# Reworked tail of the final RMS norm: last residual add split by tile, output staged and stored by token halves

A Trainium2 kernel in raw Bass, reviewed for correctness before it was run.

## The reference

~~~python
import functools
import jax, jax.numpy as jnp
from jax import lax
import numpy as np
D_MODEL = 2048
BATCH = 1
SEQ = 256
DEPTH = 2
DEC_BATCH = 1
DEC_SEQ = 64
PAST_LEN = 256
CHUNK = 64
N_A = (DEPTH + 1) // 2
N_C = DEPTH // 2
EPS = 1e-6
RET_HEADS = 8
RET_DK = 128
RET_DV = 128
RET_WIDTH = RET_HEADS * RET_DV
POOL_WINDOWS = (2, 4, 8, 16)
POOL_GROUPS = 4
POOL_WIDTH = D_MODEL // 2
POOL_GROUP_DIM = POOL_WIDTH // POOL_GROUPS
POOL_BUF = max(POOL_WINDOWS) - 1
IN_A = 2 * RET_HEADS * RET_DK + 2 * RET_WIDTH + POOL_WIDTH
ML_HEADS = 8
ML_DK = 128
ML_DV = 256
ML_QK = ML_HEADS * ML_DK
ML_V = ML_HEADS * ML_DV
ML_CONV = 4
IN_C = 2 * ML_QK + 2 * ML_V + 2 * ML_HEADS
D_FF = 5632
FFN_CONV = 3
kernel_name = 'streaming_retention_pool_mlstm_convffn'
def rms_norm(x, g):
    xf = x.astype(jnp.float32)
    y = xf * lax.rsqrt(jnp.mean(xf * xf, -1, keepdims=True) + EPS)
    return (y * g.astype(jnp.float32)).astype(x.dtype)
def head_rms(x):
    return x * lax.rsqrt(jnp.mean(x * x, -1, keepdims=True) + EPS)
def rotary(x, pos):
    half = x.shape[-1] // 2
    inv = 1.0 / (10000.0 ** jnp.linspace(0.0, 1.0, half, dtype=jnp.float32))
    ang = pos.astype(jnp.float32)[:, None] * inv[None, :]
    cos = jnp.cos(ang)[None, :, None, :]
    sin = jnp.sin(ang)[None, :, None, :]
    xf = x.astype(jnp.float32)
    x1, x2 = xf[..., :half], xf[..., half:]
    return jnp.concatenate([x1 * cos - x2 * sin, x1 * sin + x2 * cos], -1)
def causal_dwconv(ext, w, L):
    acc = ext[:, 0:L] * w[0]
    for j in range(1, w.shape[0]):
        acc = acc + ext[:, j:j + L] * w[j]
    return acc
def run_chunks(step, carry, seqs):
    L = seqs[0].shape[1]
    if L <= CHUNK:
        return step(carry, *seqs)
    n = L // CHUNK
    split = lambda a: jnp.moveaxis(a.reshape(a.shape[0], n, CHUNK, *a.shape[2:]), 1, 0)
    carry, ys = lax.scan(lambda c, xs: step(c, *xs), carry, tuple(split(a) for a in seqs))
    ys = jnp.moveaxis(ys, 0, 1)
    return carry, ys.reshape(ys.shape[0], L, *ys.shape[3:])
def retention_chunk(S, q, k, v, log_gamma):
    L = q.shape[1]
    idx = jnp.arange(L, dtype=jnp.float32)
    diff = idx[:, None] - idx[None, :]
    dec = jnp.where(diff >= 0, jnp.exp(log_gamma[:, None, None] * jnp.maximum(diff, 0.0)), 0.0)
    s = jnp.einsum('blhd,bmhd->bhlm', q, k) * dec
    intra = jnp.einsum('bhlm,bmhe->blhe', s, v)
    q_dec = jnp.exp((idx[:, None] + 1.0) * log_gamma)
    inter = jnp.einsum('blhd,bhde->blhe', q, S) * q_dec[None, :, :, None]
    k_dec = jnp.exp((L - 1.0 - idx[:, None]) * log_gamma)
    S_new = (jnp.exp(L * log_gamma)[None, :, None, None] * S
             + jnp.einsum('blhd,blhe->bhde', k * k_dec[None, :, :, None], v))
    return S_new, intra + inter
def mlstm_chunk(carry, q, k, v, ig, lf):
    C, n, m = carry
    L = q.shape[1]
    causal = jnp.tril(jnp.ones((L, L), bool))
    b = jnp.moveaxis(jnp.cumsum(lf, 1), 1, 2)
    i = jnp.moveaxis(ig, 1, 2)
    dlog = jnp.where(causal, b[..., :, None] - b[..., None, :] + i[..., None, :], -jnp.inf)
    inter_log = b + m[..., None]
    m_t = jnp.maximum(inter_log, jnp.max(dlog, -1))
    dw = jnp.exp(dlog - m_t[..., None])
    iw = jnp.exp(inter_log - m_t)
    s = jnp.einsum('blhd,bmhd->bhlm', q, k) * dw
    iw_t = jnp.moveaxis(iw, 1, 2)[..., None]
    num = jnp.einsum('bhlm,bmhe->blhe', s, v) + jnp.einsum('blhd,bhde->blhe', q, C) * iw_t
    den = jnp.sum(s, -1) + jnp.einsum('blhd,bhd->bhl', q, n) * iw
    floor = jnp.maximum(jnp.abs(den), jnp.exp(-m_t))
    h = num / jnp.moveaxis(floor, 1, 2)[..., None]
    m_L = m_t[..., -1]
    w_end = jnp.exp(b[..., -1:] - b + i - m_L[..., None])
    decay = jnp.exp(b[..., -1] + m - m_L)
    C_new = decay[..., None, None] * C + jnp.einsum('bhs,bshd,bshe->bhde', w_end, k, v)
    n_new = decay[..., None] * n + jnp.einsum('bhs,bshd->bhd', w_end, k)
    return (C_new, n_new, m_L), h
def multiscale_pool(u, buf, pos):
    Bn, L, P = u.shape
    ext = jnp.concatenate([buf.astype(u.dtype), u], 1)
    cz = jnp.concatenate([jnp.zeros((Bn, 1, P), jnp.float32), jnp.cumsum(ext.astype(jnp.float32), 1)], 1)
    cz = cz.reshape(Bn, POOL_BUF + L + 1, POOL_GROUPS, POOL_GROUP_DIM)
    end = cz[:, POOL_BUF + 1:]
    means = []
    for j, w in enumerate(POOL_WINDOWS):
        start = cz[:, POOL_BUF + 1 - w:POOL_BUF + 1 - w + L, j]
        cnt = jnp.minimum(pos + 1, w).astype(jnp.float32)[None, :, None]
        means.append((end[:, :, j] - start) / cnt)
    mean = jnp.stack(means, 2)
    pooled = mean - u.reshape(Bn, L, POOL_GROUPS, POOL_GROUP_DIM).astype(jnp.float32)
    return pooled, ext[:, -POOL_BUF:]
def retention_pool_mixer(h, pos, S0, pool_buf, w_in, w_pool, pool_scale, w_out):
    Bn, L, _ = h.shape
    proj = h @ w_in
    qw = RET_HEADS * RET_DK
    q = proj[..., :qw].reshape(Bn, L, RET_HEADS, RET_DK)
    k = proj[..., qw:2 * qw].reshape(Bn, L, RET_HEADS, RET_DK)
    v = proj[..., 2 * qw:2 * qw + RET_WIDTH].reshape(Bn, L, RET_HEADS, RET_DV).astype(jnp.float32)
    g = proj[..., 2 * qw + RET_WIDTH:2 * qw + 2 * RET_WIDTH].astype(jnp.float32)
    u = proj[..., 2 * qw + 2 * RET_WIDTH:]
    q = rotary(q, pos)
    k = rotary(k, pos) * (RET_DK ** -0.5)
    log_gamma = jnp.log1p(-(2.0 ** (-5.0 - jnp.arange(RET_HEADS, dtype=jnp.float32))))
    step = functools.partial(retention_chunk, log_gamma=log_gamma)
    S, o = run_chunks(step, S0.astype(jnp.float32), (q, k, v))
    ret = head_rms(o).reshape(Bn, L, RET_WIDTH) * jax.nn.silu(g)
    pooled, new_buf = multiscale_pool(u, pool_buf, pos)
    pool = jnp.einsum('blgc,gcd->blgd', pooled, w_pool).reshape(Bn, L, POOL_WIDTH) * pool_scale
    y = jnp.concatenate([ret.astype(h.dtype), pool.astype(h.dtype)], -1) @ w_out
    return y, S, new_buf
def mlstm_mixer(h, conv_buf, C0, n0, m0, w_in, conv_w, conv_b, b_i, b_f, norm_g, w_out):
    Bn, L, _ = h.shape
    proj = h @ w_in
    qk_pre = proj[..., :2 * ML_QK]
    v = proj[..., 2 * ML_QK:2 * ML_QK + ML_V].reshape(Bn, L, ML_HEADS, ML_DV).astype(jnp.float32)
    o = proj[..., 2 * ML_QK + ML_V:2 * ML_QK + 2 * ML_V].astype(jnp.float32)
    ig = proj[..., 2 * ML_QK + 2 * ML_V:2 * ML_QK + 2 * ML_V + ML_HEADS].astype(jnp.float32) + b_i
    fg = proj[..., 2 * ML_QK + 2 * ML_V + ML_HEADS:].astype(jnp.float32) + b_f
    ext = jnp.concatenate([conv_buf.astype(qk_pre.dtype), qk_pre], 1)
    qk = jax.nn.silu((causal_dwconv(ext, conv_w, L) + conv_b).astype(jnp.float32))
    q = qk[..., :ML_QK].reshape(Bn, L, ML_HEADS, ML_DK)
    k = qk[..., ML_QK:].reshape(Bn, L, ML_HEADS, ML_DK) * (ML_DK ** -0.5)
    lf = jax.nn.log_sigmoid(fg)
    carry0 = (C0.astype(jnp.float32), n0.astype(jnp.float32), m0.astype(jnp.float32))
    (C, n, m), hh = run_chunks(mlstm_chunk, carry0, (q, k, v, ig, lf))
    hh = head_rms(hh) * norm_g.astype(jnp.float32).reshape(ML_HEADS, ML_DV)
    y = (hh.reshape(Bn, L, ML_V) * jax.nn.sigmoid(o)).astype(h.dtype) @ w_out
    return y, C, n, m, ext[:, -(ML_CONV - 1):]
def conv_ffn(h, buf, w_up, w_gate, conv_w, conv_b, w_down):
    L = h.shape[1]
    up = h @ w_up
    gate = h @ w_gate
    ext = jnp.concatenate([buf.astype(gate.dtype), gate], 1)
    act = jax.nn.gelu(causal_dwconv(ext, conv_w, L) + conv_b)
    return (act * up) @ w_down, ext[:, -(FFN_CONV - 1):]
def trunk(x, pos, ret_S, pool_buf, ml_C, ml_n, ml_m, ml_conv, ffn_buf, p):
    o_S, o_pool, o_C, o_n, o_m, o_conv, o_ffn = [], [], [], [], [], [], []
    for l in range(DEPTH):
        h = rms_norm(x, p['norm_mix'][l])
        if l % 2 == 0:
            a = l // 2
            y, S, pb = retention_pool_mixer(h, pos, ret_S[a], pool_buf[a], p['w_in_a'][a], p['w_pool'][a],
                                            p['pool_scale'][a], p['w_out_a'][a])
            o_S.append(S)
            o_pool.append(pb)
        else:
            c = l // 2
            y, C, n, m, cb = mlstm_mixer(h, ml_conv[c], ml_C[c], ml_n[c], ml_m[c], p['w_in_c'][c],
                                         p['conv_c_w'][c], p['conv_c_b'][c], p['b_i'][c], p['b_f'][c],
                                         p['ml_norm'][c], p['w_out_c'][c])
            o_C.append(C)
            o_n.append(n)
            o_m.append(m)
            o_conv.append(cb)
        x = x + y
        y, fb = conv_ffn(rms_norm(x, p['norm_ffn'][l]), ffn_buf[l], p['w_up'][l], p['w_gate'][l],
                         p['ffn_conv_w'][l], p['ffn_conv_b'][l], p['w_down'][l])
        o_ffn.append(fb)
        x = x + y
    return (rms_norm(x, p['norm_final']), jnp.stack(o_S), jnp.stack(o_pool), jnp.stack(o_C),
            jnp.stack(o_n), jnp.stack(o_m), jnp.stack(o_conv), jnp.stack(o_ffn))
def setup_inputs(seed: int = 0) -> dict:
    key = jax.random.key(seed)
    ks = iter(jax.random.split(key, 40))
    nrm = lambda shape, scale: scale * jax.random.normal(next(ks), shape, jnp.float32)
    return {
        'x_prompt': nrm((BATCH, SEQ, D_MODEL), 1.0),
        'x_sample': nrm((DEC_BATCH, DEC_SEQ, D_MODEL), 1.0),
        'state_ret': nrm((N_A, DEC_BATCH, RET_HEADS, RET_DK, RET_DV), 0.3),
        'cache_pool': nrm((N_A, DEC_BATCH, POOL_BUF, POOL_WIDTH), 1.0),
        'state_mlstm_C': nrm((N_C, DEC_BATCH, ML_HEADS, ML_DK, ML_DV), 0.3),
        'state_mlstm_n': nrm((N_C, DEC_BATCH, ML_HEADS, ML_DK), 0.3),
        'state_mlstm_m': nrm((N_C, DEC_BATCH, ML_HEADS), 1.0),
        'cache_mlstm_conv': nrm((N_C, DEC_BATCH, ML_CONV - 1, 2 * ML_QK), 1.0),
        'cache_ffn_conv': nrm((DEPTH, DEC_BATCH, FFN_CONV - 1, D_FF), 1.0),
        'norm_mix': 1.0 + nrm((DEPTH, D_MODEL), 0.02),
        'norm_ffn': 1.0 + nrm((DEPTH, D_MODEL), 0.02),
        'norm_final': 1.0 + nrm((D_MODEL,), 0.02),
        'w_in_a': nrm((N_A, D_MODEL, IN_A), D_MODEL ** -0.5),
        'w_pool': nrm((N_A, POOL_GROUPS, POOL_GROUP_DIM, POOL_GROUP_DIM), POOL_GROUP_DIM ** -0.5),
        'pool_scale': 1.0 + nrm((N_A, POOL_WIDTH), 0.1),
        'w_out_a': nrm((N_A, RET_WIDTH + POOL_WIDTH, D_MODEL), (RET_WIDTH + POOL_WIDTH) ** -0.5),
        'w_in_c': nrm((N_C, D_MODEL, IN_C), D_MODEL ** -0.5),
        'conv_c_w': nrm((N_C, ML_CONV, 2 * ML_QK), 0.5),
        'conv_c_b': nrm((N_C, 2 * ML_QK), 0.01),
        'b_i': nrm((N_C, ML_HEADS), 0.1),
        'b_f': jnp.linspace(3.0, 6.0, ML_HEADS, dtype=jnp.float32)[None, :] + nrm((N_C, ML_HEADS), 0.1),
        'ml_norm': 1.0 + nrm((N_C, ML_V), 0.02),
        'w_out_c': nrm((N_C, ML_V, D_MODEL), ML_V ** -0.5),
        'w_up': nrm((DEPTH, D_MODEL, D_FF), D_MODEL ** -0.5),
        'w_gate': nrm((DEPTH, D_MODEL, D_FF), D_MODEL ** -0.5),
        'ffn_conv_w': nrm((DEPTH, FFN_CONV, D_FF), 0.6),
        'ffn_conv_b': nrm((DEPTH, D_FF), 0.01),
        'w_down': nrm((DEPTH, D_FF, D_MODEL), D_FF ** -0.5),
    }
def reference(x_prompt, x_sample, state_ret, cache_pool, state_mlstm_C, state_mlstm_n, state_mlstm_m,
              cache_mlstm_conv, cache_ffn_conv, norm_mix, norm_ffn, norm_final, w_in_a, w_pool, pool_scale,
              w_out_a, w_in_c, conv_c_w, conv_c_b, b_i, b_f, ml_norm, w_out_c, w_up, w_gate, ffn_conv_w,
              ffn_conv_b, w_down):
    p = dict(norm_mix=norm_mix, norm_ffn=norm_ffn, norm_final=norm_final, w_in_a=w_in_a, w_pool=w_pool,
             pool_scale=pool_scale, w_out_a=w_out_a, w_in_c=w_in_c, conv_c_w=conv_c_w, conv_c_b=conv_c_b,
             b_i=b_i, b_f=b_f, ml_norm=ml_norm, w_out_c=w_out_c, w_up=w_up, w_gate=w_gate,
             ffn_conv_w=ffn_conv_w, ffn_conv_b=ffn_conv_b, w_down=w_down)
    f32 = jnp.float32
    B0, T0 = x_prompt.shape[0], x_prompt.shape[1]
    dt = x_prompt.dtype
    pos_p = jnp.arange(T0, dtype=jnp.int32)
    (y_prompt, p_ret, p_pool, p_C, p_n, p_m, p_conv, p_ffn) = trunk(
        x_prompt, pos_p,
        jnp.zeros((N_A, B0, RET_HEADS, RET_DK, RET_DV), f32),
        jnp.zeros((N_A, B0, POOL_BUF, POOL_WIDTH), dt),
        jnp.zeros((N_C, B0, ML_HEADS, ML_DK, ML_DV), f32),
        jnp.zeros((N_C, B0, ML_HEADS, ML_DK), f32),
        jnp.zeros((N_C, B0, ML_HEADS), f32),
        jnp.zeros((N_C, B0, ML_CONV - 1, 2 * ML_QK), dt),
        jnp.zeros((DEPTH, B0, FFN_CONV - 1, D_FF), dt), p)
    pos_s = PAST_LEN + jnp.arange(x_sample.shape[1], dtype=jnp.int32)
    (y_sample, s_ret, s_pool, s_C, s_n, s_m, s_conv, s_ffn) = trunk(
        x_sample, pos_s, state_ret, cache_pool, state_mlstm_C, state_mlstm_n, state_mlstm_m,
        cache_mlstm_conv, cache_ffn_conv, p)
    return (y_prompt, y_sample, p_ret, p_pool, p_C, p_n, p_m, p_conv, p_ffn,
            s_ret, s_pool, s_C, s_n, s_m, s_conv, s_ffn)
_drawn_inputs = setup_inputs
def setup_inputs(seed=0):
    import zlib
    import numpy as np
    out = dict(_drawn_inputs(seed))
    spreads = {}
    factors = {'norm_final': 2.91, 'ml_norm': 7.11, 'ffn_conv_b': 7.157}
    for name, (base, spread) in spreads.items():
        noise = np.random.default_rng([zlib.crc32(name.encode()), seed]).standard_normal(out[name].shape)
        drawn = base * np.exp(spread * noise) if base else spread * noise
        out[name] = __import__('jax').numpy.asarray(drawn.astype(out[name].dtype))
    for name, factor in factors.items():
        out[name] = (out[name] * factor).astype(out[name].dtype)
    return out
~~~

## The kernel before

This version passed the check below.

Parts that the change does not touch are left out, as marked.

~~~python
from contextlib import ExitStack, contextmanager
import numpy as np
import concourse.bass as bass
from concourse import mybir
F32 = mybir.dt.float32
F32R = mybir.dt.float32r
ALU = mybir.AluOpType
ACT = mybir.ActivationFunctionType
P = 128
D_MODEL, SEQ, DEC_SEQ, PAST_LEN = 2048, 256, 64, 256
T = SEQ + DEC_SEQ
HEADS, DK = 8, 128
RET_DV, ML_DV = 128, 256
POOL_WIDTH, POOL_GROUPS, POOL_BUF = 1024, 4, 15
ML_CONV, FFN_CONV = 4, 3
D_FF, EPS = 5632, 1e-6
KT = D_MODEL // P
FT = D_FF // P
BLOCKS = (16, 16, 12)
RING = 4
UK, UM = 4, 2
UW = UK * UM * P
AHEAD = RING - 1
U_HEADS = 0
U_POOL = U_HEADS + HEADS * 8
U_OUTA = U_POOL + POOL_GROUPS * 4
U_FFN0 = U_OUTA + KT // UM * 4
FFN_UNITS = FT // UM * 8 + KT // UM * FT // UK
U_ML = U_FFN0 + FFN_UNITS
U_GATES = U_ML + 4
GATE_UNITS = 2
U_OUTC = U_ML + GATE_UNITS + HEADS * 12
U_FFN1 = U_OUTC + KT // UM * 4
UNITS = U_FFN1 + FFN_UNITS
PR_HEADS = 0
PR_POOL = PR_HEADS + HEADS * 2
PR_OUTA = PR_POOL + POOL_GROUPS
PR_FFN0 = PR_OUTA + KT // UM
FFN_PAIRS = FT + len(BLOCKS) * KT // UM
PR_ML = PR_FFN0 + FFN_PAIRS
PR_OUTC = PR_ML + HEADS * 3
PR_FFN1 = PR_OUTC + KT // UM
PR_END = PR_FFN1 + FFN_PAIRS
# ... lines 44 to 51 left out
COL = Layout()
# ... lines 53 to 58 left out
CON = Layout()
# ... lines 60 to 62 left out
RET_TABLE = SEQ + DEC_SEQ
# ... lines 64 to 99 left out
def trunk_kernel(nc, x_in, weights, w_pool_in, cols_in, consts_in, ret_tables_in, ret_state_in, ml_state_in,
                 y_out, ret_out, pool_out, c_out, m_out, conv_out, ffn_out, m_scratch):
    with ExitStack() as ctx:
        def sb(name, width, dt=F32, parts=P):
            return ctx.enter_context(nc.sbuf_tensor(name, [parts, width], dt))
        def sem(name):
            return ctx.enter_context(nc.semaphore(name))
        x = sb("x", KT * T)
        a_hi, a_lo = sb("a_hi", KT * T, F32R), sb("a_lo", KT * T, F32R)
        b_hi, b_lo = sb("b_hi", KT * T, F32R), sb("b_lo", KT * T, F32R)
        raw = sb("raw", RING * UW)
        w_hi, w_lo = sb("w_hi", RING * UW, F32R), sb("w_lo", RING * UW, F32R)
        cols = sb("cols", COL.width)
        con = sb("con", CON.width)
        rt = sb("rt", T)
        sq_sum, sq_one = sb("sq_sum", T), sb("sq_one", T)
        std = sb("std", T)
        ffn_rows = sb("ffn_rows", 2 * FT * 4)
        WORK = 11400
        work = sb("work", WORK)
        used = [0]
        def piece(width, restart=False):
            if restart:
                used[0] = 0
            at = used[0]
            used[0] += width
            assert used[0] <= WORK, used
            return work[:, at:at + width]
        EXT = POOL_BUF + SEQ + POOL_BUF + DEC_SEQ
        SC = SEQ + P + DEC_SEQ
        w_pool = piece(2048, restart=True)
        sin_r = piece(T)
        ret_table, ret_s0 = piece(RET_TABLE), piece(RET_DV)
        heads_only = used[0]
        first_sq = work[:, heads_only + 6 * T:heads_only + 6 * T + 16 * T]
        q_t, k_pad, q_swap, k_swap, cos_r = (piece(w) for w in (T, 3 * P, T, T, T))
        v_pad, z_g, tanh_g, gate = (piece(w) for w in (3 * P, T, T, T))
# ... lines 137 to 147 left out
        QE = 3 + SEQ + 3 + DEC_SEQ
        QW = QE - 3
        TP = 3 * P
        QP = SEQ + 3 + P
        VW = ML_DV + 1
# ... lines 153 to 160 left out
        m_b = piece(TP)
        late_x, dw = piece(4 * P), piece(4 * P)
        sm_t = dw
        iw_b, q_iw = piece(DEC_SEQ), piece(P)
        kw_tok = piece(TP)
        vm_pad, vm_tok = piece(2 * TP), piece(3 * VW)
        c_in, c_new = piece(VW), piece(2 * VW)
        o_z = piece(2 * T)
        floor_, floor_sq, m_std, m_rs = (piece(3) for _ in range(4))
        GE = 2 + SEQ + 2 + DEC_SEQ
        GW = GE - 2
        g_ext = piece(2 * GE, restart=True)
        g_conv, g_act = piece(2 * GW), piece(2 * GW)
        up = piece(2 * T)
        sq_last, z = piece(2 * T), piece(KT * T)
        def two(ap, width=T):
            return ap.rearrange("p (m t) -> p m t", m=2)
        def tile(ap, t):
            return ap[:, bass.ds(t * T, T)]
        def tiles(ap, t):
            return ap[:, bass.ds(t * T, 2 * T)]
        def col(name, i=0, at=0):
            return cols[:, bass.ds(i + (COL[name] + at), 1)]
        ident, ones = con[:, CON["ident"]:CON["ident"] + P], con[:, CON["ones"]:CON["ones"] + P]
        eps, eps4 = con[:, CON["eps"]:CON["eps"] + 1], con[:, CON["eps4"]:CON["eps4"] + 1]
        late = con[:, CON["late"]:CON["late"] + SEQ]
        def blocks(ap, width):
            return ap.rearrange("p (n t) -> p n t", n=3)[:, :, 0:width]
        gb = ctx.enter_context(nc.psum_tensor("gb", [P, 4, 512], F32))
        ab = ctx.enter_context(nc.psum_tensor("ab", [P, 4, 512], F32))
        def bank(b, m):
            return gb[:, 2 * b + m, 0:T]
        def banks(b):
            return gb[:, 2 * b:2 * b + 2, 0:T]
        def both(ap):
            return ap.unsqueeze(1).to_broadcast([P, 2, T])
        def sems(text):
            return [sem(name) for name in text.split()]
        raw_loaded = [sem(f"raw_loaded{s}") for s in range(RING)]
        x_loaded = [sem(f"x_loaded{n}") for n in range(5)]
        mix_loaded, cols_loaded, con_loaded, w_pool_loaded, ret_table_loaded, ret_s0_loaded, c_loaded = sems(
            "mix_loaded cols_loaded con_loaded w_pool_loaded ret_table_loaded ret_s0_loaded c_loaded")
        ret_stored, c_stored, y_stored, rows_stored = sems("ret_stored c_stored y_stored rows_stored")
        hi_ready, lo_ready, unit_used, pair_taken = sems("hi_ready lo_ready unit_used pair_taken")
        a_hi_ready, a_ready, sq_done, pool_step = sems("a_hi_ready a_ready sq_done pool_step")
        norm_sum, norm_std, rt_ready = sems("norm_sum norm_std rt_ready")
        first_squares, first_sum, last_squares, z_ready = sems("first_squares first_sum last_squares z_ready")
        dve_step, = sems("dve_step")
        qk_raw, qk_ready, ret_intra, v_tok_ready, ret_state, mix_ready = sems(
            "qk_raw qk_ready ret_intra v_tok_ready ret_state mix_ready")
        ret_scores, v_turned, ret_summed, ret_sq_sum = sems("ret_scores v_turned ret_summed ret_sq_sum")
        gate_tanh, ret_sq, ret_std, mix_hi = sems("gate_tanh ret_sq ret_std mix_hi")
        b_ready, = sems("b_ready")
        pooled_ready, pool_summed, pool_hi = sems("pooled_ready pool_summed pool_hi")
        conv_ready, up_ready, f_ready, gelu_ready, up_hi = sems("conv_ready up_ready f_ready gelu_ready up_hi")
        gates_dve, gates_act, gates_turned, gates_tok = sems(
            "gates_dve gates_act gates_turned gates_tok")
        rows_in_dram, m_loaded = sems("rows_in_dram m_loaded")
        qk_conv, qk_tanh_ready, qk_silu, late_ready, iw_ready, dw_ready, ml_intra, vm_tok_ready = sems(
            "qk_conv qk_tanh_ready qk_silu late_ready iw_ready dw_ready ml_intra vm_tok_ready")
        ml_scores, vm_turned, ml_summed, num_sq_ready, ml_state, ml_var, ml_std, ml_rs = sems(
            "ml_scores vm_turned ml_summed num_sq_ready ml_state ml_var ml_std ml_rs")
        h_ready, h_turned, o_tanh_ready, ml_y, ml_y_hi, ml_b_ready = sems(
# ... lines 224 to 234 left out
        def _(sp):
# ... lines 236 to 259 left out
            load_x(4, 12, 4)
            sp.dma_start(con[:], consts_in).then_inc(con_loaded, 16)
            sp.dma_start(cols[:, KT:], cols_in[:, KT:]).then_inc(cols_loaded, 16)
            sp.dma_start(ret_table, ret_tables_in[0]).then_inc(ret_table_loaded, 16)
# ... lines 264 to 288 left out
            def load_m(h):
                sp.dma_start(m_b, m_scratch[bass.ds(h, 1)].to_broadcast([P, TP])).then_inc(m_loaded, 16)
            def ml_load(h, j, i=None):
                load(Unit(U_ML + GATE_UNITS + 12 + j) if i is None else Unit(U_ML + GATE_UNITS + 24 + j, i, 12))
# ... lines 293 to 303 left out
            for j in range(12):
                ml_load(1, j)
            with sp.Fori(0, HEADS - 2) as i:
                for j in range(12):
                    ml_load(i + 2, j, i)
            loads(U_OUTC, 12)
            sp.wait_ge(ml_state, HEADS)
            sp.dma_start(c_out[HEADS - 1], c_new).then_inc(c_stored, 16)
            sp.dma_start(conv_out, conv_rows).then_inc(rows_stored, 16)
            sp.dma_start(m_out, g_m[0:HEADS, 0:2]).then_inc(rows_stored, 16)
            loads(U_OUTC + 12, UNITS - U_OUTC - 12)
            sp.wait_ge(f_ready, FT)
            sp.dma_start(ffn_out, ffn_rows[:]).then_inc(rows_stored, 16)
            for g in range(4):
                sp.wait_ge(y_ready, g + 1)
                sp.dma_start(y_out[:, g * 4 * T:(g + 1) * 4 * T], z[:, g * 4 * T:(g + 1) * 4 * T])\
                    .then_inc(y_stored, 16)
            sp.wait_ge(ret_stored, 16 * HEADS)
            sp.wait_ge(c_stored, 16 * HEADS)
            sp.wait_ge(rows_stored, 16 * 4)
            sp.wait_ge(y_stored, 16 * 4)
        @block.gpsimd
        def _(pool):
            step = Count(pool_step)
            def add_square(t, sem_, at):
                pool.wait_ge(pool_step, step.value())
                pool.wait_ge(sem_, at)
                pool.wait_ge(cols_loaded, 16)
                step.inc(nc.gpsimd.tensor_tensor(sq_one[:], tile(x, t), tile(x, t), ALU.mult))
                pool.wait_ge(pool_step, step.value())
                step.inc(nc.gpsimd.tensor_tensor(sq_sum[:], sq_sum[:], sq_one[:], ALU.add))
            def squares(norm, pair, pairs=KT // 2):
                if norm > 1:
                    pool.wait_ge(norm_sum, norm)
                step.inc(nc.gpsimd.memset(sq_sum[:], 0.0))
                with counted(pool, pairs, [(step, 4)]) as i:
                    for m in range(2):
                        add_square(i * 2 + m, pair_taken, i + (pair + 1))
                pool.wait_ge(pool_step, step.value())
                nc.gpsimd.tensor_copy(sq_one[:, 0:1], sq_sum[:, 0:1]).then_inc(sq_done, 1)
            squares(1, PR_OUTA)
            squares(2, PR_ML - KT // 2)
# ... lines 346 to 348 left out
        def _(pe):
            def unit(u, kg, groups, hi, lo, b, taken=None, outs=UM):
                pe.wait_ge(lo_ready, u.number(1))
                if kg == 0 and taken is not None:
                    pe.wait_ge(pair_taken, taken)
                for m in range(outs):
                    for k in range(UK):
                        at = u.slot * UW + (k * outs + m) * P
                        t = (kg * UK + k) * T
                        for n, (w, v) in enumerate(((w_hi, hi), (w_hi, lo), (w_lo, hi))):
                            last = nc.tensor.matmul(bank(b, m), w[:, at:at + P], v[:, t:t + T],
                                                    start=kg == k == n == 0,
                                                    stop=kg == groups - 1 and k == UK - 1 and n == 2)
                last.then_inc(unit_used, 1)
            def small(out, lhs, rhs, start=True, stop=True):
                return nc.tensor.matmul(out, lhs, rhs, start=start, stop=stop)
            def first_norm():
                pe.wait_ge(con_loaded, 16)
                pe.wait_ge(first_sum, 1)
                small(ab[:, 0, 0:T], ones, first_sq[:, 0:T]).then_inc(norm_sum, 1)
            def norm(k, more=((con_loaded, 16),)):
                pe.wait_ge(sq_done, k)
                pe.wait_ge(*more[0])
                parts = [sq_sum[:], *more[1:]]
                for n, part in enumerate(parts):
                    last = small(ab[:, 0, 0:T], ones, part, start=n == 0, stop=n == len(parts) - 1)
                last.then_inc(norm_sum, 1)
            def turn(out, src, width, parts=P):
                return nc.tensor.transpose(out, src, ident[0:parts, 0:parts])
            def ret_scores_of(h):
                pe.wait_ge(qk_ready, h + 1)
                for n in range(3):
                    turn(ab[:, 0, n * P:(n + 1) * P], k_pad[:, n * P:(n + 1) * P], P)
                small(ab[:, 2, 0:SEQ], k_t[:, 0:P], q_t[:, 0:SEQ])
                small(ab[:, 2, SEQ:SEQ + P], k_t[:, P:SEQ], q_t[:, P:SEQ])
                small(ab[:, 2, SEQ + P:SC], k_pad[:, SEQ:3 * P], q_t[:, SEQ:T]).then_inc(ret_scores, 1)
            def ret_turn_v(h):
                pe.wait_ge(pair_taken, h * 2 + 2)
                for n in range(3):
                    last = turn(ab[:, 1, n * P:(n + 1) * P], v_pad[:, n * P:(n + 1) * P], P)
                last.then_inc(v_turned, 1)
            def ret_sums(h):
# ... lines 391 to 401 left out
            def ret_square_sum(h):
                pe.wait_ge(ret_sq, h + 1)
                small(ab[:, 1, 0:T], ones, o_sq).then_inc(ret_sq_sum, 1)
            def pool_product(j):
                pe.wait_ge(pooled_ready, j + 1)
# ... lines 407 to 519 left out
            def ml_scores_of(h):
# ... lines 521 to 526 left out
                small(ab[:, 2, SEQ:TP], k[:, P:SEQ], q[:, P:SEQ])
                small(ab[:, 2, TP:4 * P], k[:, s:s + P], q[:, s:s + P]).then_inc(ml_scores, 1)
            def ml_turn_v(h):
                pe.wait_ge(pair_taken, h * 3 + (PR_ML + 2))
                for e in range(2):
                    for n in range(3):
# ... lines 533 to 536 left out
            def ml_sums(h):
# ... lines 538 to 549 left out
                small(ab[:, 0, VW:VW + P], k2, v2[:, 0:P])
                small(ab[:, 1, VW:2 * VW - P], k2, v2[:, P:VW]).then_inc(ml_summed, 1)
            def ml_turn_h(h):
                pe.wait_ge(h_ready, h + 1)
# ... lines 554 to 588 left out
                if j == 3:
                    ml_turn_h(0)
            with pe.Fori(0, HEADS // 2 - 1) as i:
                for d in range(2):
                    for j in range(12):
                        ml_head(i * 2 + (2 + d), j, Unit(U_ML + GATE_UNITS + 24 + 12 * d + j, i, 24), d)
                        if j == 0:
                            ml_turn_h(i * 2 + (1 + d))
            def after_c(kg):
                if kg == 0:
                    ml_turn_h(HEADS - 1)
            def before_c(kg):
                pe.wait_ge(ml_b_ready, 2 * kg + 2)
            out_pairs(U_OUTC, PR_OUTC, after_c, before_c)
            ffn(U_FFN1, PR_FFN1, 3, 24, FT // 2)
            norm(4, ((last_squares, 1), sq_last[:, 0:T], sq_last[:, T:2 * T]))
        @block.scalar
        def _(act):
            def split(u):
                if not u.exists:
                    return
                act.wait_ge(raw_loaded[u.slot], u.turn(16, 16))
                if u.i is not None or u.first >= RING:
                    act.wait_ge(unit_used, u.number(1 - RING))
                at = u.slot * UW
                nc.scalar.activation(w_hi[:, at:at + UW], raw[:, at:at + UW], ACT.Copy).then_inc(hi_ready, 1)
            def a_upper(p, weight, sem_, at):
                act.wait_ge(sem_, at)
                act.wait_ge(mix_loaded if weight == "mix0" else cols_loaded, 16)
                for m in range(2):
                    last = nc.scalar.activation(tile(a_hi, p * 2 + m), tile(x, p * 2 + m), ACT.Copy,
                                                scale=col(weight, p * 2, m))
                last.then_inc(a_hi_ready, 1)
            def norm(k):
                act.wait_ge(norm_sum, k + 1)
                nc.scalar.activation(std[:], ab[:, 0, 0:T], ACT.Sqrt, scale=1.0 / D_MODEL, bias=eps)\
                    .then_inc(norm_std, 1)
            def ret_gate(h):
                act.wait_ge(pair_taken, h * 2 + 2)
                nc.scalar.activation(tanh_g, z_g, ACT.Tanh, scale=0.5).then_inc(gate_tanh, 1)
            def ret_squares(h):
                act.wait_ge(ret_summed, h + 1)
                nc.scalar.activation(mix, ab[:, 3, 0:T], ACT.Copy)
                nc.scalar.activation(o_sq, ab[:, 3, 0:T], ACT.Square).then_inc(ret_sq, 1)
            def ret_std_of(h):
                act.wait_ge(ret_sq_sum, h + 1)
                nc.scalar.activation(o_std, ab[:, 1, 0:T], ACT.Sqrt, scale=4.0 / RET_DV, bias=eps4)\
                    .then_inc(ret_std, 1)
            def ret_mix(h):
                act.wait_ge(mix_ready, h + 1)
                act.wait_ge(cols_loaded, 16)
                nc.scalar.activation(tile(b_hi, h), mix, ACT.Copy).then_inc(mix_hi, 1)
            def ret_tail(h, j):
                if j == 1:
# ... lines 643 to 656 left out
            for q in range(4):
# ... lines 658 to 661 left out
                nc.scalar.activation(first_sq[:, q * 4 * T:(q + 1) * 4 * T], x[:, q * 4 * T:(q + 1) * 4 * T],
                                     ACT.Square).then_inc(first_squares, 1)
            for u in range(8, 8 + AHEAD):
                split(Unit(u))
            for j in range(8):
                split(Unit(8 + AHEAD + j))
                if j == 0:
                    act.wait_ge(con_loaded, 16)
                    norm(0)
                if j == 2:
# ... lines 672 to 694 left out
                        if kg == 1:
                            a_upper(i, weight, pair_taken, i + (pair0 + 1))
            def extra_a(kg):
                if kg == 2:
                    pool_upper(3)
            out_pairs(U_OUTA, PR_OUTA, "ffn0", extra_a)
            def ffn_gelu(g):
                act.wait_ge(conv_ready, g + 1)
                nc.scalar.activation(g_act, g_conv, ACT.Gelu_apprx_tanh).then_inc(gelu_ready, 1)
            def ffn_upper(g, t):
                act.wait_ge(up_ready, g + 1)
                act.wait_ge(cols_loaded, 16)
                nc.scalar.activation(tiles(b_hi, t), up, ACT.Copy).then_inc(up_hi, 1)
            def z_of(p):
                for m in range(2):
                    last = nc.scalar.activation(tile(z, p * 2 + m), tile(x, p * 2 + m), ACT.Copy,
                                                scale=col("final", p * 2, m))
                last.then_inc(z_ready, 1)
            def ffn(unit0, pair0, k_norm, g0, weight, next_weight):
                for b, (f, k, u0, p0, down_u, down_p) in enumerate(ffn_blocks(unit0, pair0)):
                    g = g0 + f // 2
                    for j in range(8):
                        split(Unit(u0 + AHEAD + j))
                        if j == 1 and b == 0:
                            a_upper(KT // UM - 1, weight, pair_taken, p0)
                        if j == 2 and b == 0:
                            norm(k_norm)
                        if j == 6:
                            ffn_gelu(g)
                    with act.Fori(0, k // 2 - 1) as i:
                        for j in range(8):
# ... lines 726 to 741 left out
                    else:
                        for p in range(1, KT // UM):
                            for kg in range(groups):
# ... lines 745 to 747 left out
                                elif kg == 1:
                                    act.wait_ge(pair_taken, down_p + p)
                                    z_of(p - 1)
            ffn(U_FFN0, PR_FFN0, 1, 0, "ffn0", "mix1")
# ... lines 752 to 768 left out
            def qk_tanh_of(h):
                act.wait_ge(qk_conv, h + 1)
                nc.scalar.activation(two(qk_tanh, QW), qk, ACT.Tanh, scale=0.5).then_inc(qk_tanh_ready, 1)
            def ml_weights(h):
                act.wait_ge(late_ready, h + 1)
# ... lines 774 to 776 left out
            def ml_squares(h):
                act.wait_ge(ml_summed, h + 1)
                nc.scalar.activation(blocks(num_sq, ML_DV), ab[:, 0:3, 0:ML_DV], ACT.Square).then_inc(num_sq_ready, 1)
            def ml_std_of(h):
                act.wait_ge(ml_var, h + 1)
                nc.scalar.activation(m_std, m_std, ACT.Sqrt, scale=4.0).then_inc(ml_std, 1)
            def ml_h(h):
                act.wait_ge(ml_rs, h + 1)
# ... lines 785 to 788 left out
            def o_tanh_of(h):
                act.wait_ge(pair_taken, h * 3 + (PR_ML + 3))
                nc.scalar.activation(o_tanh, o_z, ACT.Tanh, scale=0.5).then_inc(o_tanh_ready, 1)
            def ml_upper(h):
# ... lines 793 to 829 left out
                    ml_squares(0)
                if j == 2:
                    ml_std_of(0)
                if j == 3:
                    ml_h(0)
                if j == 5:
                    ml_upper(0)
                ml_steps(1, j)
            with act.Fori(0, HEADS - 2) as i:
                for j in range(12):
                    split(Unit(U_ML + AHEAD + GATE_UNITS + 24 + j, i, 12))
                    ml_tail(i + 1, j)
                    ml_steps(i + 2, j)
            out_pairs(U_OUTC, PR_OUTC, "ffn1", lambda kg: ml_tail(HEADS - 1, kg))
            ffn(U_FFN1, PR_FFN1, 3, FT // 2, "ffn1", None)
            act.wait_ge(pair_taken, PR_END)
            nc.scalar.activation(sq_last, tiles(x, KT - 2), ACT.Square).then_inc(last_squares, 1)
            z_of(KT // UM - 1)
            norm(4)
        @block.vector
        def _(dve):
            step = Count(dve_step)
            V = nc.vector
            def own():
                dve.wait_ge(dve_step, step.value())
            def split(u):
                if not u.exists:
                    return
                dve.wait_ge(hi_ready, u.number(1))
                at = u.slot * UW
                if u.i is None and U_GATES <= u.first < U_GATES + GATE_UNITS:
                    r, w = (v[:, at:at + UW].rearrange("p (k c) -> p k c", k=2 * UK)[:, :, P // 2:P] for v in (raw, w_hi))
# ... lines 862 to 865 left out
            def a_lower(p, weight, ready):
# ... lines 867 to 871 left out
                last.then_inc(a_ready, 1)
            def norm(k):
                dve.wait_ge(norm_std, k + 1)
                V.reciprocal(rt[:], std[:]).then_inc(rt_ready, 1)
                dve.wait_ge(rt_ready, k + 1)
            def used(u_last):
                dve.wait_ge(unit_used, u_last)
            def add_to_x(p, b, units, taken):
                used(units)
                V.tensor_tensor(two(tiles(x, p * 2)), banks(b), two(tiles(x, p * 2)), ALU.add)\
                    .then_inc(pair_taken, 1)
                dve.wait_ge(pair_taken, taken)
            half = slice(0, P // 2), slice(P // 2, P)
            def ret_rotated(h, units, cos, sin):
                used(units)
                for dst, swap, m in ((q_t, q_swap, 0), (k_t, k_swap, 1)):
                    V.tensor_tensor(dst, bank(0, m), cos, ALU.mult)
                    V.tensor_tensor(swap[half[0], :], bank(0, m)[half[1], :], sin[half[1], :], ALU.mult)
                    last = V.tensor_tensor(swap[half[1], :], bank(0, m)[half[0], :], sin[half[0], :], ALU.mult)
                last.then_inc(pair_taken, 1)
                dve.wait_ge(pair_taken, h * 2 + 1)
            def ret_qk(h, units):
                ret_rotated(h, units, cos_r, sin_r)
# ... lines 895 to 901 left out
            def first_qk_scaled():
                dve.wait_ge(qk_raw, 1)
                V.tensor_tensor(q_t, q_t, rt[:], ALU.mult)
                V.tensor_tensor(k_t, k_t, rt[:], ALU.mult).then_inc(qk_ready, 1)
                dve.wait_ge(qk_ready, 1)
            def ret_weigh(h):
# ... lines 908 to 917 left out
            def ret_tail(h, j, stored=True):
                if j == 0:
                    used(h * 8 + 8)
                    V.tensor_tensor(v_t, bank(1, 0), rt[:], ALU.mult)
                    V.tensor_tensor(z_g, bank(1, 1), rt[:], ALU.mult).then_inc(pair_taken, 1)
                if j == 2:
                    dve.wait_ge(gate_tanh, h + 1)
                    dve.wait_ge(pair_taken, h * 2 + 2)
                    V.scalar_tensor_tensor(gate, tanh_g, 1.0, z_g, ALU.add, ALU.mult)
                    dve.wait_ge(v_turned, h + 1)
# ... lines 928 to 948 left out
            def pool_steps(j, units):
# ... lines 950 to 962 left out
                V.tensor_tensor(ext[:, :, s0:EXT], src[:, :, SEQ:T], both(rt[:])[:, :, SEQ:T], ALU.mult)\
                    .then_inc(pair_taken, 1)
                dve.wait_ge(pair_taken, taken)
                rows = pool_rows[:, 4 * j * POOL_BUF:4 * (j + 1) * POOL_BUF]\
                    .rearrange("p (m g t) -> p m g t", m=2, g=2)
# ... lines 968 to 987 left out
            def pool_lower(j):
                dve.wait_ge(pool_hi, j + 1)
                for m in range(2):
                    t = HEADS + 2 * j + m
                    V.scalar_tensor_tensor(tile(b_lo, t), ab[:, 2 + m, 0:T], col("pool_scale", 0, 2 * (POOL_GROUPS - 1 - j) + m),
                                           tile(b_hi, t).bitcast(F32), ALU.mult, ALU.subtract).then_inc(b_ready, 1)
            dve.wait_ge(mix_loaded, 16)
            V.memset(k_pad[:, T:3 * P], 0.0)
# ... lines 996 to 1000 left out
            split(Unit(8))
            dve.wait_ge(first_squares, 4)
            w = 8 * T
            step.inc(V.tensor_tensor(first_sq[:, 0:w], first_sq[:, 0:w], first_sq[:, w:2 * w], ALU.add))
            own()
            split(Unit(9))
            dve.wait_ge(con_loaded, 16)
            first_qk()
            for w in (4 * T, 2 * T):
                step.inc(V.tensor_tensor(first_sq[:, 0:w], first_sq[:, 0:w], first_sq[:, w:2 * w], ALU.add))
                own()
            V.tensor_tensor(first_sq[:, 0:T], first_sq[:, 0:T], first_sq[:, T:2 * T], ALU.add).then_inc(first_sum, 1)
            split(Unit(10))
            for j in range(8):
# ... lines 1015 to 1078 left out
            def ffn_conv(layer, t, g, units, taken):
# ... lines 1080 to 1086 left out
                V.tensor_tensor(ext[:, :, s0:GE], banks(0)[:, :, SEQ:T], both(rt[:])[:, :, SEQ:T], ALU.mult)\
                    .then_inc(pair_taken, 1)
                dve.wait_ge(pair_taken, taken)
                rows = ffn_rows[:, bass.ds(t * 4 + layer * FT * 4, 8)].rearrange("p (m g t) -> p m g t", m=2, g=2)
                for n in range(FFN_CONV):
# ... lines 1092 to 1106 left out
            def ffn_up(g, units, taken):
                used(units)
                V.tensor_tensor(two(up), banks(1), both(rt[:]), ALU.mult).then_inc(pair_taken, 1)
                dve.wait_ge(pair_taken, taken)
                dve.wait_ge(gelu_ready, g + 1)
                act_ = two(g_act, GW)
# ... lines 1113 to 1115 left out
            def ffn_lower(g, t):
                dve.wait_ge(up_hi, g + 1)
                V.tensor_tensor(tiles(b_lo, t), up, tiles(b_hi, t).bitcast(F32), ALU.subtract).then_inc(f_ready, 1)
            def ffn(layer, unit0, pair0, k_norm, g0, weight, next_weight, a_base):
                V.memset(two(g_ext, GE)[:, :, 0:2], 0.0)
# ... lines 1121 to 1171 left out
            C_S = 0.25 * DK ** -0.5
# ... lines 1173 to 1224 left out
            def ml_qk(h, units, b):
# ... lines 1226 to 1231 left out
                V.tensor_tensor(ext[:, :, s0:QE], banks(b)[:, :, SEQ:T], both(rt[:])[:, :, SEQ:T], ALU.mult)\
                    .then_inc(pair_taken, 1)
                dve.wait_ge(pair_taken, h * 3 + (PR_ML + 1))
                rows = conv_rows[:, bass.ds(h * 12, 12)].rearrange("p (m g t) -> p m g t", m=2, g=2)
                for n in range(ML_CONV):
# ... lines 1237 to 1252 left out
            def ml_silu(h):
                dve.wait_ge(qk_conv, h + 1)
                dve.wait_ge(qk_tanh_ready, h + 1)
                V.scalar_tensor_tensor(qk, two(qk_tanh, QW), 1.0, qk, ALU.add, ALU.mult).then_inc(qk_silu, 1)
            def gate_of(n, h, at=0):
                return g_tok[:, bass.ds(h + (n * P + at), 1)]
# ... lines 1259 to 1273 left out
            def ml_v(h, units, b):
                used(units)
                V.tensor_tensor(two(vm_pad, TP)[:, :, 0:T], banks(b), both(rt[:]), ALU.mult).then_inc(pair_taken, 1)
            def ml_v_tok(h):
                dve.wait_ge(vm_turned, h + 1)
# ... lines 1279 to 1305 left out
            def ml_rs_of(h):
                dve.wait_ge(ml_std, h + 1)
                V.reciprocal(m_rs, m_std).then_inc(ml_rs, 1)
            def ml_o(h, units, b):
                used(units)
                V.tensor_tensor(two(o_z), banks(b), both(rt[:]), ALU.mult).then_inc(pair_taken, 1)
            def ml_gate(h):
                dve.wait_ge(o_tanh_ready, h + 1)
# ... lines 1314 to 1389 left out
            with counted(dve, HEADS // 2 - 1, [(step, 16)]) as i:
                for d in range(2):
                    first = i * 24 + (U_ML + GATE_UNITS + 24 + 12 * d)
                    for j in range(12):
                        split(Unit(U_ML + AHEAD + GATE_UNITS + 24 + 12 * d + j, i, 24))
                        if j == 0:
                            ml_o(i * 2 + (1 + d), first, 1 - d)
                        ml_tail(i * 2 + (1 + d), j)
                        ml_steps(i * 2 + (2 + d), j, first, d)
            def extra_c(kg):
                if kg == 0:
                    ml_o(HEADS - 1, U_OUTC, 1)
                ml_tail(HEADS - 1, kg)
            out_pairs(U_OUTC, PR_OUTC, "ffn1", 24, lambda kg: None, extra_c)
            ffn(1, U_FFN1, PR_FFN1, 3, FT // 2, "ffn1", None, 32)
            add_to_x(KT // UM - 1, 1, UNITS, PR_END)
            norm(4)
            dve.wait_ge(z_ready, KT // UM)
            for q in range(4):
                y = z[:, q * 4 * T:(q + 1) * 4 * T].rearrange("p (k t) -> p k t", k=4)
                V.tensor_tensor(y, y, rt[:].unsqueeze(1).to_broadcast([P, 4, T]), ALU.mult).then_inc(y_ready, 1)
    return nc
def shape_constants():
    pos = np.arange(T, dtype=np.float32)
    assert PAST_LEN == SEQ
    inv = (1.0 / (np.float32(10000.0) ** np.linspace(0.0, 1.0, DK // 2, dtype=np.float32))).astype(np.float32)
    ang = (pos[:, None] * inv[None, :]).astype(np.float32).astype(np.float64).T
    lg = np.log1p(-(2.0 ** (-5.0 - np.arange(HEADS, dtype=np.float64))))
    con = np.zeros((P, CON.width), np.float32)
    def put(name, value, rows=P):
        at, width = CON.at[name]
        con[0:rows, at:at + width] = np.asarray(value).reshape(rows, width)
    put("cos", np.concatenate([np.cos(ang)] * 2))
    put("sin", np.concatenate([np.sin(ang), -np.sin(ang)]))
    s, t = np.arange(P)[:, None], np.arange(SEQ)[None, :]
    put("late", np.where(t >= s, 0.0, 1e4))
# ... lines 1426 to 1432 left out
    put("gamma_l", np.tile(np.exp(DEC_SEQ * lg), (P, 1)))
    fix = np.stack([(2 << j) / np.minimum(np.arange(16) + 1, 2 << j) for j in range(POOL_GROUPS)])
    put("pool_fix", np.tile(fix.reshape(1, -1), (P, 1)))
# ... lines 1436 to 1445 left out
def kernel(**inputs):
# ... lines 1447 to 1511 left out
    ml_state = np.concatenate([a["state_mlstm_C"][0, 0], a["state_mlstm_n"][0, 0][:, :, None]], 2)
    con, tables = shape_constants()
    nc = bacc.Bacc("TRN2", target_bir_lowering=False, num_devices=1)
    arrays, args = {}, []
    for name, v in (("x", x), ("weights", weights), ("w_pool", w_pool), ("cols", cols), ("consts", con),
                    ("ret_tables", tables), ("ret_state", a["state_ret"][0, 0]), ("ml_state", ml_state)):
        arrays[f"in_{name}"] = np.ascontiguousarray(v)
        args.append(nc.dram_tensor(f"in_{name}", v.shape, F32, kind="ExternalInput").ap())
    for name, shape in (("y", (P, KT * T)), ("ret", (HEADS, P, 2 * RET_DV)), ("pool", (P, 16 * POOL_BUF)),
                        ("c", (HEADS, P, 2 * ML_DV + 2)), ("m", (HEADS, 2)), ("conv", (P, 16 * 6)),
                        ("ffn", (P, 2 * FT * 4))):
        args.append(nc.dram_tensor(f"out_{name}", shape, F32, kind="ExternalOutput").ap())
    args.append(nc.dram_tensor("m_scratch", (HEADS, 3 * P), F32, kind="Internal").ap())
    trunk_kernel(nc, *args)
    got = run_bass_kernel_spmd(nc, [arrays], core_ids=[0]).results[0]
    y = got["out_y"].reshape(P, KT, T).transpose(2, 1, 0).reshape(T, D_MODEL)
    ret = got["out_ret"].reshape(HEADS, P, 2, RET_DV)
    pool = got["out_pool"].reshape(P, 8, 2, POOL_BUF)
    c = got["out_c"]
    conv = got["out_conv"].reshape(P, HEADS, 2, 2, 3)
    ffn = got["out_ffn"].reshape(P, 2, FT, 2, 2)
    out = [y[None, :SEQ], y[None, SEQ:]]
    for g in range(2):
        out += [ret[None, None, :, :, g],
                pool[:, :, g].transpose(2, 1, 0).reshape(1, 1, POOL_BUF, POOL_WIDTH),
                c[None, None, :, :, g * (ML_DV + 1):g * (ML_DV + 1) + ML_DV],
                c[None, None, :, :, g * (ML_DV + 1) + ML_DV],
                got["out_m"][:, g].reshape(1, 1, HEADS),
                conv[:, :, :, g].transpose(3, 2, 1, 0).reshape(1, 1, 3, 2 * HEADS * DK),
                ffn[:, :, :, g].transpose(1, 3, 2, 0).reshape(2, 1, 2, D_FF)]
    return tuple(np.ascontiguousarray(v) for v in out)
~~~

## The change

The change shortens the serial chain after the last matmul. The last residual add is issued one tile at a time, so that squaring on ScalarE and the sum-of-squares matmuls on TensorE start earlier. The Sqrt table is loaded ahead of its use. The staging buffer `z` is laid out as two token halves, so that VectorE can invert, scale and hand over the first 160 tokens before it inverts the second 160. The host unpacks `out_y` in the new order.

~~~diff
--- before.py
+++ after.py
@@ -117,8 +117,9 @@
         ffn_rows = sb("ffn_rows", 2 * FT * 4)
         WORK = 11400
         work = sb("work", WORK)
         used = [0]
+        HALF = T // 2
         def piece(width, restart=False):
             if restart:
                 used[0] = 0
             at = used[0]
@@ -172,8 +173,12 @@
         g_ext = piece(2 * GE, restart=True)
         g_conv, g_act = piece(2 * GW), piece(2 * GW)
         up = piece(2 * T)
         sq_last, z = piece(2 * T), piece(KT * T)
+        def y_piece(ap, g):
+            return ap[:, g * KT // 2 * HALF:(g + 1) * KT // 2 * HALF]
+        def z_tile(t):
+            return z.rearrange("p (h k t) -> p h k t", h=2, k=KT)[:, :, t, :]
         def two(ap, width=T):
             return ap.rearrange("p (m t) -> p m t", m=2)
         def tile(ap, t):
             return ap[:, bass.ds(t * T, T)]
@@ -203,9 +208,10 @@
         ret_stored, c_stored, y_stored, rows_stored = sems("ret_stored c_stored y_stored rows_stored")
         hi_ready, lo_ready, unit_used, pair_taken = sems("hi_ready lo_ready unit_used pair_taken")
         a_hi_ready, a_ready, sq_done, pool_step = sems("a_hi_ready a_ready sq_done pool_step")
         norm_sum, norm_std, rt_ready = sems("norm_sum norm_std rt_ready")
-        first_squares, first_sum, last_squares, z_ready = sems("first_squares first_sum last_squares z_ready")
+        first_squares, first_sum, last_added, last_squares, z_ready, rt_half = sems(
+            "first_squares first_sum last_added last_squares z_ready rt_half")
         dve_step, = sems("dve_step")
         qk_raw, qk_ready, ret_intra, v_tok_ready, ret_state, mix_ready = sems(
             "qk_raw qk_ready ret_intra v_tok_ready ret_state mix_ready")
         ret_scores, v_turned, ret_summed, ret_sq_sum = sems("ret_scores v_turned ret_summed ret_sq_sum")
@@ -315,10 +321,9 @@
             sp.wait_ge(f_ready, FT)
             sp.dma_start(ffn_out, ffn_rows[:]).then_inc(rows_stored, 16)
             for g in range(4):
                 sp.wait_ge(y_ready, g + 1)
-                sp.dma_start(y_out[:, g * 4 * T:(g + 1) * 4 * T], z[:, g * 4 * T:(g + 1) * 4 * T])\
-                    .then_inc(y_stored, 16)
+                sp.dma_start(y_piece(y_out, g), y_piece(z, g)).then_inc(y_stored, 16)
             sp.wait_ge(ret_stored, 16 * HEADS)
             sp.wait_ge(c_stored, 16 * HEADS)
             sp.wait_ge(rows_stored, 16 * 4)
             sp.wait_ge(y_stored, 16 * 4)
@@ -365,15 +370,11 @@
             def first_norm():
                 pe.wait_ge(con_loaded, 16)
                 pe.wait_ge(first_sum, 1)
                 small(ab[:, 0, 0:T], ones, first_sq[:, 0:T]).then_inc(norm_sum, 1)
-            def norm(k, more=((con_loaded, 16),)):
+            def norm(k):
                 pe.wait_ge(sq_done, k)
-                pe.wait_ge(*more[0])
-                parts = [sq_sum[:], *more[1:]]
-                for n, part in enumerate(parts):
-                    last = small(ab[:, 0, 0:T], ones, part, start=n == 0, stop=n == len(parts) - 1)
-                last.then_inc(norm_sum, 1)
+                small(ab[:, 0, 0:T], ones, sq_sum[:]).then_inc(norm_sum, 1)
             def turn(out, src, width, parts=P):
                 return nc.tensor.transpose(out, src, ident[0:parts, 0:parts])
             def ret_scores_of(h):
                 pe.wait_ge(qk_ready, h + 1)
@@ -600,9 +601,14 @@
             def before_c(kg):
                 pe.wait_ge(ml_b_ready, 2 * kg + 2)
             out_pairs(U_OUTC, PR_OUTC, after_c, before_c)
             ffn(U_FFN1, PR_FFN1, 3, 24, FT // 2)
-            norm(4, ((last_squares, 1), sq_last[:, 0:T], sq_last[:, T:2 * T]))
+            pe.wait_ge(sq_done, 4)
+            small(ab[:, 0, 0:T], ones, sq_sum[:], stop=False)
+            for m in range(2):
+                pe.wait_ge(last_squares, m + 1)
+                last = small(ab[:, 0, 0:T], ones, sq_last[:, m * T:(m + 1) * T], start=False, stop=m == 1)
+            last.then_inc(norm_sum, 1)
         @block.scalar
         def _(act):
             def split(u):
                 if not u.exists:
@@ -706,9 +712,9 @@
                 act.wait_ge(cols_loaded, 16)
                 nc.scalar.activation(tiles(b_hi, t), up, ACT.Copy).then_inc(up_hi, 1)
             def z_of(p):
                 for m in range(2):
-                    last = nc.scalar.activation(tile(z, p * 2 + m), tile(x, p * 2 + m), ACT.Copy,
+                    last = nc.scalar.activation(z_tile(p * 2 + m), two(tile(x, p * 2 + m), HALF), ACT.Copy,
                                                 scale=col("final", p * 2, m))
                 last.then_inc(z_ready, 1)
             def ffn(unit0, pair0, k_norm, g0, weight, next_weight):
                 for b, (f, k, u0, p0, down_u, down_p) in enumerate(ffn_blocks(unit0, pair0)):
@@ -841,10 +847,13 @@
                     ml_tail(i + 1, j)
                     ml_steps(i + 2, j)
             out_pairs(U_OUTC, PR_OUTC, "ffn1", lambda kg: ml_tail(HEADS - 1, kg))
             ffn(U_FFN1, PR_FFN1, 3, FT // 2, "ffn1", None)
-            act.wait_ge(pair_taken, PR_END)
-            nc.scalar.activation(sq_last, tiles(x, KT - 2), ACT.Square).then_inc(last_squares, 1)
+            nc.scalar.preload_act_table(ACT.Sqrt)
+            for m in range(2):
+                act.wait_ge(last_added, m + 1)
+                nc.scalar.activation(sq_last[:, m * T:(m + 1) * T], tile(x, KT - 2 + m), ACT.Square)\
+                    .then_inc(last_squares, 1)
             z_of(KT // UM - 1)
             norm(4)
         @block.vector
         def _(dve):
@@ -1401,14 +1410,22 @@
                     ml_o(HEADS - 1, U_OUTC, 1)
                 ml_tail(HEADS - 1, kg)
             out_pairs(U_OUTC, PR_OUTC, "ffn1", 24, lambda kg: None, extra_c)
             ffn(1, U_FFN1, PR_FFN1, 3, FT // 2, "ffn1", None, 32)
-            add_to_x(KT // UM - 1, 1, UNITS, PR_END)
-            norm(4)
+            used(UNITS)
+            for m in range(2):
+                t = KT - 2 + m
+                V.tensor_tensor(tile(x, t), bank(1, m), tile(x, t), ALU.add).then_inc(last_added, 1)
+            dve.wait_ge(norm_std, 5)
             dve.wait_ge(z_ready, KT // UM)
-            for q in range(4):
-                y = z[:, q * 4 * T:(q + 1) * 4 * T].rearrange("p (k t) -> p k t", k=4)
-                V.tensor_tensor(y, y, rt[:].unsqueeze(1).to_broadcast([P, 4, T]), ALU.mult).then_inc(y_ready, 1)
+            for tokens in range(2):
+                at = slice(tokens * HALF, (tokens + 1) * HALF)
+                V.reciprocal(rt[:, at], std[:, at]).then_inc(rt_half, 1)
+                dve.wait_ge(rt_half, tokens + 1)
+                for half in range(2):
+                    y = y_piece(z, 2 * tokens + half).rearrange("p (k t) -> p k t", k=KT // 2)
+                    V.tensor_tensor(y, y, rt[:, at].unsqueeze(1).to_broadcast([P, KT // 2, HALF]), ALU.mult)\
+                        .then_inc(y_ready, 1)
     return nc
 def shape_constants():
     pos = np.arange(T, dtype=np.float32)
     assert PAST_LEN == SEQ
@@ -1523,9 +1540,9 @@
         args.append(nc.dram_tensor(f"out_{name}", shape, F32, kind="ExternalOutput").ap())
     args.append(nc.dram_tensor("m_scratch", (HEADS, 3 * P), F32, kind="Internal").ap())
     trunk_kernel(nc, *args)
     got = run_bass_kernel_spmd(nc, [arrays], core_ids=[0]).results[0]
-    y = got["out_y"].reshape(P, KT, T).transpose(2, 1, 0).reshape(T, D_MODEL)
+    y = got["out_y"].reshape(P, 2, KT, T // 2).transpose(1, 3, 2, 0).reshape(T, D_MODEL)
     ret = got["out_ret"].reshape(HEADS, P, 2, RET_DV)
     pool = got["out_pool"].reshape(P, 8, 2, POOL_BUF)
     c = got["out_c"]
     conv = got["out_conv"].reshape(P, HEADS, 2, 2, 3)
~~~

## The check

The check is the build for the chip, then a run in the instruction-level simulator with its race detector on. The run must end, and the outputs must be finite and agree with the reference within bounds. The ways it can end:

A. it passes
B. a data race: two accesses to the same memory (SBUF, PSUM or DRAM) that nothing orders, a PSUM bank conflict among them
C. a semaphore race: a wait that different increments can meet, or an increment or clear that is not ordered with a wait and can change what the wait sees
D. deadlock or hang: instructions wait on each other for ever, whether the build finds the cycle, the simulator stops, or the run times out
E. NaN or inf turns up in an output or on the way
F. wrong values: finite, but they differ from the reference by more than the check allows
G. a read of memory that was never written or still holds another tile's data, or an access out of bounds
H. the build refuses the kernel: no space, an operand or instruction that the hardware rules do not allow, or a check of the builder such as low-precision accumulation
I. the chip stops the program with an error

## The review, before the run

**Layout of z.** `HALF` is 160 and `KT` is 16. `g * KT // 2 * HALF` parses as `((g*16)//2)*160`, which is 1280g, so the four pieces cover 0..5120 exactly.
- `z_tile(t)` gives [P, 2, 160] at h·2560 + t·160. The input `two(tile(x, …), HALF)` has the same shape.
- Piece `2 * tokens + half` starts at tokens·2560 + half·1280. That is k = 0..7 or 8..15 of one token half, viewed as [P, 8, 160] against `rt[:, at]` broadcast to that shape.
- SP sends the same pieces in order 0..3, and `y_ready` rises in that order.
- The host's `reshape(P, 2, KT, T // 2).transpose(1, 3, 2, 0)` gives (h, t, k, p), so tokens and features fall in the right order.

**Last add.** `used(UNITS)` covers every matmul before VectorE reads `bank(1, m)`, the same two banks that `add_to_x(…, 1, …)` read. `last_added` reaches 1, then 2. ScalarE waits `m + 1` before each Square and has seen both values before `z_of(KT // UM - 1)`.

`pair_taken` now stops at PR_END − 1. The visible wait for PR_END on ScalarE is gone. `sq_last` carries the last pair, so GpSimd's fourth `squares` should need only seven pairs. That call is among the omitted lines.

**PSUM bank of the norm.** The first matmul into `ab[:, 0, 0:T]` now runs after `sq_done` 4 alone, before any `last_squares`. The risk is overwriting the bank while ScalarE's `norm(3)` still reads it.
- That read raises `norm_std` to 4, and VectorE waits for it before the FFN's `pair_taken` increments.
- GpSimd's squares and TensorE's later FFN pairs both wait on `pair_taken`, so the read is ordered first.
- Start is set on the first matmul only and stop on the third. Nothing else uses this bank meanwhile, so the open group is safe.

`sq_sum` is complete at `sq_done` 4. Each half of `sq_last` is read after `last_squares` m+1.

**Dropped wait.** TensorE's `norm` no longer waits for `con_loaded`. `first_norm` waits for it earlier on the same queue.

**std and rt.**
- ScalarE rewrites `std` after `last_added`, which follows VectorE's earlier reads.
- VectorE waits `norm_std` 5 (norms 0 to 4) and `z_ready` 8.
- Each half reciprocal is followed by `dve.wait_ge(rt_half, tokens + 1)`, so the multiply never reads a stale `rt`. The second reciprocal touches columns the first multiplies do not read.

**Reuse of work.** `sq_last` and `z` keep their addresses. `z_of` now spreads each tile over both halves, but every z write still waits for down-projection pairs of the last FFN block. The mLSTM reads by the compute engines are ordered before that. Stores of `c_new` and the row buffers could matter only if they overlap `z`. The old code also filled most of `z` during this block, so their protection should be unchanged, though the omitted lines hide the offsets.

**Python scope.** `for half in range(2)` rebinds the tuple that `ret_rotated` closes over, but only after its last call. `used` in the vector body is the local function. Six semaphore names match six targets. `z_of` receives Python integers, so `z_tile` indexes statically.

**Numerics.** The operations and sum order are unchanged, apart from splitting the adds and squares by tile and the reciprocal by token half, and regrouping the multiplies. Square and Copy are filler functions in every table set according to the Trainium skill's page "ScalarE: Activation LUTs", so the early Sqrt load does not disturb them.

**Least trusted place:** `nc.scalar.preload_act_table(ACT.Sqrt)`. Nothing shown confirms that the builder offers this call in this form. If it does not, the build stops there. The hidden `squares(4, …)` call comes second.

Chances: A 87%, B 3%, C 1%, D 2%, E 0.5%, F 1.5%, G 1%, H 3.5%, I 0.5%.

Forecast: A

## The result

The version passed the check. It also gave the right result on a Trainium2 chip.

## Which parts matter

Each of these was run through the same check:

- the change without its part at lines 319 to 375 (from `sp.dma_start(y_out[:, g * 4 * T:(g + 1) * 4 * T], z[:, g * 4 * T:(g + `) of the kernel before: passed the check
- the change without its part at lines 1405 to 1527 (from `add_to_x(KT // UM - 1, 1, UNITS, PR_END)`) of the kernel before: deadlocked ("DeadlockException: Deadlock detected! / simulate(): machine quiescent with 19 timeline(s) still parked — deadlock: /   core 0 I-10855: parked on SemWait { wait: SyncWait { sync_type: semaphore, id: 133, ant_name: Some("last_added"), wait_mode: sem_ge_imm, wait_value: Some(1), wait_reg: None }, receive_overhead_ns: 8 }")

## Why

**Every new wait has its increment.** ScalarE's tail waits `act.wait_ge(last_added, m + 1)` for 1 and 2. VectorE raises it twice with `V.tensor_tensor(tile(x, t), bank(1, m), tile(x, t), ALU.add).then_inc(last_added, 1)`, after `used(UNITS)`, so the matmul results are complete.

The run without lines 1405 to 1527 shows what this pairing carries. In that version ScalarE still waits for `last_added` 1 before its first Square. The old VectorE tail does its add first, raises only `pair_taken`, and then waits in `norm(4)` for `norm_std` 5. ScalarE's `norm(4)`, which would raise that, stands after the blocked Square. TensorE cannot finish the sum either, because it waits for `last_squares` 1. Nothing holds `last_added` back in a cycle; no instruction increments it. The simulator names exactly that wait: `last_added`, `wait_value: Some(1)`.

The converse loss is `pair_taken`, which now ends at PR_END − 1. The full version ended, so no wait for PR_END remained.

**The partial sum in PSUM.** TensorE opens the group with `small(ab[:, 0, 0:T], ones, sq_sum[:], stop=False)` after `sq_done` 4. It then waits `pe.wait_ge(last_squares, m + 1)` before each half of `sq_last`. Only the first matmul has `start`, and only `m == 1` has `stop`, so the other two add to the sum. On the chip, a second `start` would overwrite the earlier parts, giving finite but wrong values. A wait fixed at 1 would leave the read of the second half unordered with its Square. Neither slip was run.

**std and rt.** ScalarE writes `std` after `norm_sum` reaches 5, which follows both `last_squares` and therefore both adds on VectorE. The adds follow VectorE's earlier reads of `std`. VectorE waits `dve.wait_ge(norm_std, 5)`, which counts norms 0 to 4. Each half of `rt` is written by a reciprocal and guarded by `dve.wait_ge(rt_half, tokens + 1)` before the multiplies read it. The Trainium skill's page "VectorE: DVE Perf Modes" says that the engine's own drain does not make such a read safe. Removing that wait was not run.

**The layout of z.** `z_tile(t)` places tile t at h·2560 + t·160. `y_piece(z, g)` covers columns 1280g to 1280(g + 1). A piece is thus eight tiles of one token half, which fits `rt[:, at]`. The host's `reshape(P, 2, KT, T // 2).transpose(1, 3, 2, 0)` undoes the same order. Changing only one side would permute finite values. This was not run: the run that put the old unpacking back deadlocked before any output was compared.

VectorE multiplies only after `dve.wait_ge(z_ready, KT // UM)`, so all eight pairs are in place. Each multiply then raises `y_ready` in the order in which SP stores.

**What does not carry the result.** The run without lines 319 to 375 passed. The old slice `g * 4 * T` is also 1280g, so the stores move the same columns either way. The old TensorE `norm`, called with its default, does the same matmul with one extra wait for `con_loaded`. The full version passes without that wait; `first_norm` makes it earlier on the same queue.

**Not settled.** The TensorE and VectorE bodies that place `norm(3)` inside the FFN and the fourth call of `squares` lie in omitted lines. Their order is supported by the passing run, not by printed code. No run isolates `nc.scalar.preload_act_table(ACT.Sqrt)`; the build accepted it and the values are right. No timing is shown.

## On a chip

The version also gave the right result on a Trainium2 chip, so the result itself closes this for that run. Nothing shown says whether the simulator checks that the right activation table is active at each ScalarE instruction: the skill page "ScalarE: Activation LUTs" says a function missing from the active set raises no fault and writes wrong values, and that a pass of the compiler back end normally prevents this by putting a load before every activation that needs one. That concerns the early Sqrt load, followed here by Square and Copy, which the page lists or describes as fillers found in every set only in part: it names copy and other cheap functions, and Square is inferred.

## The review in hindsight

The forecast was right. The deciding step was the count "`last_added` reaches 1, then 2. ScalarE waits `m + 1` before each Square", together with the remark that `pair_taken` stops one short and its visible waiter is gone. The run without VectorE's part deadlocks on exactly that `last_added` wait, so this was the pairing to count.

The place it trusted least, `preload_act_table`, was an open question about the builder, and the build settled it.

There is a small flaw. "Square and Copy are filler functions in every table set" goes further than its page, whose list of fillers names relu, copy, identity and abs; Square is not in it. The review computed the pieces correctly as 1280g; it did not note that the old store slice `g * 4 * T` gives the same columns. That would have shown the SP edit to be a renaming, as the run without lines 319 to 375 bears out.

## What to carry to other kernels

When a tail moves from one semaphore to a finer one, pair every new wait with the increments that meet it, in whichever engine's code they stand: here the run that lacked VectorE's increments of `last_added` stopped at ScalarE's first wait for it. Then look for waits on the last value of the old semaphore, which is no longer reached. When a store is rewritten with a new helper, compute the old and the new slice with numbers; if source and destination columns are equal, the store itself moves the same range, and what is left to check is the producer's layout, the unpacking, and that the producer has filled that range by the time of the store's wait.
